# A change to a kernel

A Trainium2 kernel in Tile. Each change is traced through the code before it is run; then its result is given, and at the end why.

## The inputs

From the reference program:

~~~python
D_MODEL = 1024
BATCH = 1
SEQ = 512
DEPTH = 1
D_MIX = D_MODEL
D_ATTN = D_MIX // 2
D_LRU = D_MIX - D_ATTN
HEAD_DIM = 64
N_ATTN_HEADS = D_ATTN // HEAD_DIM
N_LRU_BLOCKS = 8
LRU_BLOCK = D_LRU // N_LRU_BLOCKS
CONV_WIDTH = 4
LRU_C = 8.0
Q_BLOCK = 128
N_GROUPS = 4
EXPERTS_PER_GROUP = 4
N_EXPERTS = N_GROUPS * EXPERTS_PER_GROUP
TOP_K_IN_GROUP = 2
D_EXPERT = D_MODEL // 2
LN_EPS = 1e-5
RMS_EPS = 1e-6
NEG_INF = -1e30
DEEPNORM_ALPHA = (2.0 * DEPTH) ** 0.25
DEEPNORM_BETA = (8.0 * DEPTH) ** -0.25
D_IN = 3 * D_ATTN + N_ATTN_HEADS + 2 * D_LRU
_first_inputs = first_inputs
_narrow_inputs = first_inputs
GRID_W = 64
CTX_LEN = 256
NA_HEADS = 8
NA_WIN_R = 8
NA_WIN_C = 16
GQA_HEADS = 8
GQA_KV_HEADS = 2
ROPE_THETA = 10000.0
N_EXPERTS_2 = 32
TOP_K = 4
D_FF = D_MODEL
SWIGLU_LIMIT = 7.0
SWIGLU_ALPHA = 1.702
EXPERT_BLOCK = 128
NORM_EPS = 1e-6
NA_WIDTH = NA_HEADS * HEAD_DIM
GQA_WIDTH = GQA_HEADS * HEAD_DIM
GQA_KV_WIDTH = GQA_KV_HEADS * HEAD_DIM
def setup_inputs(seed=0):
    out = dict(first_inputs(seed))
    for name, value in second_inputs(seed + 1).items():
        if name != "x":
            out[name + "_2"] = value
    return out
def setup_inputs(seed=0):
    import zlib
    import numpy as np
    out = dict(_drawn_inputs(seed))
    spreads = {}
    factors = {'ctx_2': 6.953,
     'c_ctx_2': 2.818,
     'b_mod_2': 8.0,
     'g_pre_mix_2': 8.0,
     'g_post_mix_2': 8.0,
     'g_pre_ffn_2': 8.0,
     'g_post_ffn_2': 28.038,
     'rpb_2': 51.382,
     'g_qnorm_2': 8.0,
     'g_knorm_2': 8.0,
     'b_router_2': 47.466,
     'b_gu_2': 43.319,
     'b_dn_2': 64.0}
    for name, (base, spread) in spreads.items():
        noise = np.random.default_rng([zlib.crc32(name.encode()), seed]).standard_normal(out[name].shape)
        drawn = base * np.exp(spread * noise) if base else spread * noise
        out[name] = __import__('jax').numpy.asarray(drawn.astype(out[name].dtype))
    for name, factor in factors.items():
        out[name] = (out[name] * factor).astype(out[name].dtype)
    return out
~~~

## The kernel

This version passes the check below. Parts that the changes do not touch are left out, as marked.

~~~python
from contextlib import ExitStack
import itertools
import numpy as np
import concourse.bass as bass
import concourse.tile as tile
from concourse import mybir
from concourse.bass import ds
from concourse.masks import make_identity
F32 = mybir.dt.float32
F32R = mybir.dt.float32r
BF = mybir.dt.bfloat16
I32 = mybir.dt.int32
U32 = mybir.dt.uint32
AF = mybir.ActivationFunctionType
OP = mybir.AluOpType
AX = mybir.AxisListType.X
# ... lines 17 to 25 stand in the diff
SPL = {2: (-11, -10.5, -10, -9.5, -9), 1: (-0.5, -0.5, -0.5, -0.5, -0.5)}
PLAN = {2: (0, 1, 2, 3, 4, 5), 1: (-4, -3, -1, 0, 1, 2)}
# ... lines 28 to 34 stand in the diff
    def run(self):
        tc = self.tc
        with ExitStack() as es:
            self.cp = es.enter_context(tc.tile_pool(name="const", bufs=1))
            self.tiny = es.enter_context(tc.tile_pool(name="tiny", bufs=4))
            self.dp = es.enter_context(tc.tile_pool(name="dram", bufs=1, space=bass.MemoryType.DRAM))
            self.pt = es.enter_context(tc.tile_pool(name="pt", bufs=2, space=bass.MemoryType.PSUM))
            self.px = es.enter_context(tc.tile_pool(name="px", bufs=2, space=bass.MemoryType.PSUM))
            self.lsm = es.enter_context(tc.tile_pool(name="lists", bufs=1))
            self.consts()
            with ExitStack() as early, ExitStack() as late:
                for f in (self.mixer1, self.moe1, self.mixer2, self.moe2):
                    if f == self.moe2:
                        early.close()
                    with ExitStack() as ps:
                        self.ps = ps
                        if f in (self.moe1, self.moe2):
                            self.pm = self.pool("pm", 4, space=bass.MemoryType.PSUM)
                        f()
                    if f == self.mixer1:
                        self.ps = late
                        self.lg = self.pool("late", 1)
                        self.ps = early
                        self.eg = self.pool("early", 1)
    def pool(self, name, bufs, **kw):
        return self.ps.enter_context(self.tc.tile_pool(name=name, bufs=bufs, reuse_waits="tile", **kw))
    def tagged(self, tags):
        pools = {g: self.pool("t" + g, 1) for g in tags}
        r = type("R", (), {})()
        r.tile = lambda shape, dt, name, tag: pools[tag].tile(shape, dt, name=name, tag=tag)
        return r
    def mm(self, out, lhsT, rhs, start, stop):
        self.nc.tensor.matmul(out, lhsT, rhs, start=start, stop=stop)
    def mm3(self, out, ah, al, bh, bl, start, stop):
        self.mm(out, ah, bh, start, False)
        self.mm(out, ah, bl, False, False)
        self.mm(out, al, bh, False, stop)
    def rings(self, n, raw, split, first=True):
        self.wn = n
        if first and raw:
            self.rw = self.pool("raw", raw)
        self.hp = self.pool("hp", split)
        self.lp = self.pool("lp", split)
        if not first:
            self.rw = self.pool("raw", raw)
    def raw(self, src, eng=None):
        t = self.rw.tile([128, self.wn], F32, name="wraw")
        if len(src.shape) == 3:
            v = t[:, :src.shape[1] * src.shape[2]].rearrange("p (k e) -> p k e", k=src.shape[1])
        else:
            v = t[:, :src.shape[1]]
        (eng or self.nc.sync).dma_start(v, src)
        return v
    def raw_halves(self, src):
        ts = [self.raw(src[:, 1024 * a:1024 * a + 1024]) for a in range(2)]
        return [t[:, 512 * a:512 * a + 512] for t in ts for a in range(2)]
    def split(self, v):
        nc = self.nc
        k, e = v.shape[1], v.shape[2]
        h = self.hp.tile([128, 1024], F32R, name="whi")[:, :k * e].rearrange("p (k e) -> p k e", k=k)
        l = self.lp.tile([128, 1024], F32R, name="wlo")[:, :k * e].rearrange("p (k e) -> p k e", k=k)
        nc.scalar.activation(h, v, AF.Copy)
        nc.vector.tensor_sub(l, v, h.bitcast(F32))
        return h, l
    def wload(self, src):
# ... lines 100 to 115 left out
    def rsqrt(self, v, n, eps, scale=1.0):
# ... lines 117 to 119 left out
        ve.tensor_scalar(y0.bitcast(I32), a.bitcast(I32), -0.5, 1597463007.0, op0=OP.mult, op1=OP.add)
# ... lines 121 to 135 left out
    def consts(self):
# ... lines 137 to 145 left out
        jp = cp.tile([128, 128], I32, name="jp")
# ... lines 147 to 151 left out
        self.slots = cp.tile([128, 128], F32, name="slots")
        nc.gpsimd.iota(self.slots, pattern=[[1, 128]], base=0, channel_multiplier=0,
# ... lines 154 to 183 left out
    def load_silu(self, srcs):
        nc, cp = self.nc, self.cp
        s32 = cp.tile([128, 8, 32], F32, name=f"s32_{len(srcs)}")
        for i, s in enumerate(srcs):
# ... lines 188 to 191 left out
            if len(srcs) == 1:
                nc.vector.tensor_copy(s32, sc[:, :, None].to_broadcast([128, 8, 32]))
            else:
                nc.vector.tensor_copy(s32[:, :, 16 * i:16 * i + 16], sc[:, :, None].to_broadcast([128, 8, 16]))
        return s32
    def mod_steps(self, w, b, s32, i, addv, dst, dctx=None, held=True):
        nc = self.nc
        wv = w.rearrange("(p k) e -> p k e", k=8)
        row = self.modp.tile([128, 512], F32, name="modb", tag="mb", bufs=1)
# ... lines 201 to 216 left out
    def mod2_steps(self, i, held=True):
# ... lines 218 to 242 left out
    def mixer1(self):
# ... lines 244 to 248 left out
        sm = self.pool("m1_small", 1)
        pm = self.pmod = self.pool("pm", 4, space=bass.MemoryType.PSUM)
        self.pmod_tag = "pm"
        def mz(src):
            v_ = wk.tile([128, 512], F32, name="mz", tag="P", bufs=7)
# ... lines 254 to 381 left out
        xg = r8.tile([128, 4, 1030], F32, name="xg", tag="B")
# ... lines 383 to 387 left out
        def gelu(b):
            gb = gbT[:, b, :]
            tt = wk.tile([128, 512], F32, name="P", bufs=7)
# ... lines 391 to 447 left out
        sel8 = [wk.tile([128, 4, 128], F32R, name="sel8", tag="PT", bufs=4)[0:8] for _ in range(2)]
        for a in range(2):
            nc.vector.tensor_copy(sel8[a], self.ident[0:8, 4 * a:4 * a + 4, None].to_broadcast([8, 4, 128]))
# ... lines 451 to 465 left out
        def att_scores(T):
# ... lines 467 to 475 left out
            for a in range(2):
# ... lines 477 to 481 left out
                p = wk.tile([128, 512], F32, name="P", bufs=7)
# ... lines 483 to 486 left out
        def att_turn(T):
            i, n = T.i, 128 * (T.i + 1)
            T.pt = []
            for a in range(2):
# ... lines 491 to 493 left out
                v_ = wk.tile([128, 4, 128], F32, name="PT", bufs=4)
                nc.scalar.activation(v_[:, 0:i + 1, :], pt[:, :n].rearrange("p (j q) -> p j q", q=128), AF.Copy)
                T.pt.append(v_)
        def att_out(T):
            i, hc = T.i, T.hc
            if hc == 0:
                o.append([wk.tile([128, 4, 128], F32R, name="oh"), wk.tile([128, 4, 128], F32R, name="ol")])
            oh, ol = o[i]
# ... lines 502 to 506 left out
            T.sq = self.tiny.tile([128, 128], F32, name="sq", bufs=2)
            nc.scalar.activation(T.sq, po[:, 0:128], AF.Square)
            nc.scalar.activation(oh[:, hc, :], po[:, 0:128], AF.Copy, scale=gat[:, hc:hc + 1])
            nc.vector.scalar_tensor_tensor(ol[:, hc, :], po[:, 0:128], gat[:, hc:hc + 1], oh[:, hc, :].bitcast(F32),
# ... lines 511 to 530 left out
        def wout(s, hf):
            es = slice(hf * 512, hf * 512 + 512)
            H, Lo = [], []
            for k0 in (0, 2):
                v_ = self.raw(w_out[s][:, k0:k0 + 2, es])
                m_ = (nc.vector if s else nc.gpsimd).tensor_mul(v_, v_, gtm[:, None, es].to_broadcast([128, 2, 512]))
# ... lines 537 to 545 left out
        z = wk.tile([128, 512], F32, name="zero", tag="P", bufs=7)
        nc.gpsimd.memset(z, 0.0)
        with self.tc.issue_after(self.last_mul.ins):
            for Y in (self.Y1, self.Y2):
                for c in range(5):
                    nc.gpsimd.dma_start(Y[c * 128:(c + 1) * 128, :].rearrange("p (a n) -> p a n", a=2),
                                        z[:, None, :].to_broadcast([128, 2, 512]))
# ... lines 553 to 570 left out
        def tail_mm(c, hf):
# ... lines 572 to 574 left out
            oh, ol = o[c]
            for b in range(4):
                self.mm3(ps, oh[:, b, :], ol[:, b, :], wa[hf][0][b], wa[hf][1][b], b == 0, b == 3)
# ... lines 578 to 644 left out
    def router(self, loads, sm, g, s):
# ... lines 646 to 660 left out
        nc.gpsimd.tensor_mul(sw, R.wr, s[:, :, None].to_broadcast([128, 8, 32]))
        nc.gpsimd.tensor_mul(R.wr, R.wr, g[:, :, None].to_broadcast([128, 8, 32]))
        nc.vector.reduce_sum(two[:, 0, :], sw.rearrange("p k e -> p e k"), axis=AX)
        nc.vector.reduce_sum(two[:, 1, :], R.wr.rearrange("p k e -> p e k"), axis=AX)
        on = sm.tile([128, 128], F32, name="onesf", tag="gg")
# ... lines 666 to 673 left out
    def logits(self, R, c, xT, r, m=None):
# ... lines 675 to 679 left out
        l4 = self.tiny.tile([128, 128], F32, name="l4", bufs=2)
# ... lines 681 to 684 left out
        if m is not None:
            d = self.tiny.tile([128, 32], F32, name="lgm", bufs=2)
# ... lines 687 to 698 left out
    def weights_of(self, E, K, xf, w, sm, tmp):
# ... lines 700 to 702 left out
        oh = tmp.rearrange("p (c k e) -> p c k e", c=4, k=K)
        nc.vector.tensor_tensor(oh, self.slots[:, None, None, 0:E].to_broadcast([128, 4, K, E]),
                                xf[:, :, 0:K, None].to_broadcast([128, 4, K, E]), op=OP.is_equal)
        nc.vector.reduce_sum(mask, oh.rearrange("p c k e -> p c e k"), axis=AX)
        nc.vector.tensor_tensor(oh, oh, w[:, :, :, None].to_broadcast([128, 4, K, E]), op=OP.mult)
        nc.vector.reduce_sum(comb, oh.rearrange("p c k e -> p c e k"), axis=AX)
        return mask, comb
    def lists(self, E, mask, comb):
        nc, sm = self.nc, self.lsm
        L = self.L = type("L", (), {})()
# ... lines 713 to 719 left out
        pc = self.px.tile([128, 512], F32, name="px")
        for c in range(4):
            self.mm(pc[:, 0:E], self.onesb, maskb[:, c, :], c == 0, c == 3)
        pos = L.pos = sm.tile([128, 4, E], F32, name="pos")
        nc.vector.scalar_tensor_tensor(pos, ps[:, 0:4 * E].rearrange("p (c e) -> p c e", c=4), 1.0, mask,
                                       op0=OP.add, op1=OP.mult)
        nc.vector.tensor_scalar(pos, pos, -1.0, None, op0=OP.add)
        L.comb = comb
        aux = L.aux = sm.tile([128, 4, E, 6], BF, name="aux")
        for c in range(4):
            nc.vector.memset(aux[:, c, :, 0:1], 128.0 * c)
        nc.vector.tensor_copy(aux[:, :, :, 1], self.pcol[:, :, None].to_broadcast([128, 4, E]))
        nc.vector.memset(aux[:, :, :, 2:3], 1.0)
        self.w3(aux[:, :, :, 3], aux[:, :, :, 4], aux[:, :, :, 5], comb, [128, 4, E])
        L.pc, L.E = pc, E
        L.cnt = sm.tile([128, E], F32, name="cnt")
        nc.vector.tensor_copy(L.cnt, pc[:, 0:E])
    def plan(self, fixed, pairs):
        nc, sm, L = self.nc, self.esm, self.L
# ... lines 739 to 742 left out
        oh = sm.tile([E, E], F32, name="plano")
        pm = sm.tile([E, E], F32, name="planm")
        kc = sm.tile([E, 2], F32, name="planc")
        io = self.slots[:, 0:E]
        ve.tensor_scalar(kr, L.cnt, 64.0, None, op0=OP.mult)
        ve.tensor_sub(kr, kr, io)
        ve.tensor_scalar(kr[:, 0:fixed], io[:, 0:fixed], -1.0, 1e6, op0=OP.mult, op1=OP.add)
        ve.tensor_mul(oh, kr[0:E, :], self.ident[0:E, 0:E])
        nc.vector.reduce_sum(kc[:, 0:1], oh, axis=AX)
        yield
        ve.tensor_scalar(oh, kr[0:E, :], kc[:, 0:1], None, op0=OP.is_gt)
        nc.vector.reduce_sum(kc[:, 1:2], oh, axis=AX)
        ve.tensor_scalar(pm, self.rank[E][0:E, :], kc[:, 1:2], None, op0=OP.is_equal)
        yield
        for src, col, k in ((L.pos, self.pcol[0:E, :], 0), (L.comb, kc[:, 1:2], 5)):
            ve.tensor_copy(T[:, 4, :], col.to_broadcast([E, 128]))
            ps = self.pt.tile([128, 512], F32, name="pt")
            for c in range(4):
                nc.tensor.transpose(ps[0:E, c * 128:c * 128 + 128], src[:, c, :], self.ident)
            nc.scalar.activation(T[:, 0:4, :], ps[0:E, :].rearrange("p (c q) -> p c q", c=4), AF.Copy)
            yield
            ps = self.pt.tile([128, 512], F32, name="pt")
            for c in range(5):
                self.mm(ps[:, c * E:c * E + E], T[:, c, :], pm if c < 4 or k == 0 else self.ident[0:E, 0:E], True, True)
            nc.scalar.activation(X[:, k:k + 5, :], ps[:, 0:5 * E].rearrange("p (c e) -> p c e", c=5), AF.Copy)
            if k == 0:
                L.ppos, L.ex, L.rk = X[:, 0:4, :], X[:, 4, :], X[:, 9, :]
                L.exi = sm.tile([1, E], I32, name="exi")
                ve.tensor_copy(L.exi, X[0:1, 4, :])
                yield
        L.paux = sm.tile([128, 4, E, 6], BF, name="paux")
        ve.tensor_copy(L.paux[:, :, :, 0:3], L.aux[:, :, :, 0:3])
        self.w3(L.paux[:, :, :, 3], L.paux[:, :, :, 4], L.paux[:, :, :, 5], X[:, 5:9, :], [128, 4, E], ve)
        L.bpos = sm.tile([128, len(pairs), 4], F32, name="bpos")
        for j, p in enumerate(pairs):
            ve.tensor_scalar(L.bpos[:, j, :], L.ppos[:, :, p], -128.0, None, op0=OP.add)
    def overflow(self, fixed, pairs, fewer):
        nc, sm, L = self.nc, self.esm, self.L
        E, cnt, pos = L.E, L.cnt, L.pos
        nb = sm.tile([128, E], F32, name="nb")
        tmp = sm.tile([128, E], F32, name="nbt")
        pr = sm.tile([128, E], F32, name="nbp")
        nc.vector.tensor_scalar(pr, L.rk, fixed + len(pairs) - 0.5, 64.0, op0=OP.is_lt, op1=OP.mult)
        nc.vector.memset(pr[:, 0:fixed], 0.0)
        nc.vector.tensor_scalar(pr, pr, 128.0, None, op0=OP.add)
        for i in range(len(fewer)):
            nc.vector.tensor_scalar(nb, L.rk, E - sum(fewer[i:]) - 0.5, -32.0, op0=OP.is_gt, op1=OP.mult)
            nc.vector.tensor_add(pr, pr, nb)
        nc.vector.tensor_sub(tmp, cnt, pr)
        nc.vector.tensor_scalar(nb, tmp, 0.0, None, op0=OP.is_gt)
        for lim in (128.0, 256.0, 384.0):
            nc.vector.scalar_tensor_tensor(nb, tmp, lim, nb, op0=OP.is_gt, op1=OP.add)
        one = sm.tile([128, E], F32, name="onesE")
        nc.vector.memset(one, 1.0)
        L.end = sm.tile([128, E], F32, name="ovend")
        nc.vector.tensor_tensor_scan(L.end, one, nb, 0.0, op0=OP.mult, op1=OP.add)
        nc.vector.tensor_sub(tmp, L.end, nb)
        ov = L.ov = sm.tile([128, 4, E], F32, name="ov")
        ge = sm.tile([128, 4, E], F32, name="ovge")
        nc.vector.tensor_tensor(ge, pos, pr[:, None, :].to_broadcast([128, 4, E]), op=OP.is_ge)
        nc.vector.scalar_tensor_tensor(tmp, tmp, 128.0, pr, op0=OP.mult, op1=OP.subtract)
        nc.vector.tensor_tensor(ov, pos, tmp[:, None, :].to_broadcast([128, 4, E]), op=OP.add)
        nc.vector.scalar_tensor_tensor(ov, ov, 1.0, ge, op0=OP.add, op1=OP.mult)
        nc.vector.tensor_scalar(ov, ov, -1.0, None, op0=OP.add)
    def w3(self, h, m, l, w, shape, eng=None):
        ve, sm = eng or self.nc.vector, self.lsm
        r = sm.tile(shape, F32, name="w3r" + str(len(shape)))
        ve.tensor_copy(h, w)
# ... lines 811 to 820 stand in the diff
        for c in range(4):
            self.mm(ps[0:oh.shape[2], 0:6], oh[:, c, :], auxcol(c), c == 0, c == 3)
        return ps
    def list_end(self, ps, n=128):
        nc, sm = self.nc, self.esm
        sb = sm.tile([128, 6], F32, name="slsb", bufs=2)[0:n]
        nc.vector.tensor_copy(sb, ps[0:n, 0:6])
        ig = sm.tile([128, 1], I32, name="ig", bufs=4)[0:n]
        isc = sm.tile([128, 1], I32, name="isc", bufs=6)[0:n]
        f = sm.tile([128, 2], F32, name="slf", bufs=2)[0:n]
        w = sm.tile([128, 1], F32, name="slw", bufs=6)[0:n]
        nc.vector.tensor_add(f[:, 0:1], sb[:, 0:1], sb[:, 1:2])
        nc.vector.tensor_copy(ig, f[:, 0:1])
        nc.vector.tensor_scalar(f[:, 1:2], sb[:, 2:3], self.ntrash[0:n], self.trash[0:n], op0=OP.mult, op1=OP.add)
# ... lines 835 to 842 stand in the diff
        low = self.slot_pools(range(self.nraw - 2))
        if nh == 2:
            self.esm = self.pool("e_small", 1)
        self.rings(2048, 0, self.nsplit)
        if nh == 1:
            self.esm = self.pool("e_small", 1)
        self.ex = self.pool("e_x", 2)
        self.ea = self.pool("e_a", 2)
        high = self.slot_pools(range(self.nraw - 2, self.nraw))
        slots = (low + high)
        it = itertools.cycle([slots[i] for i in order])
        self.rw = type("R", (), {})()
        self.rw.tile = lambda shape, dt, name: next(it).tile(shape, dt, name=name)
    def slot_pools(self, r):
        return [self.pool(f"raw{i}", 1) for i in r]
    def mm_block(self, B, ps, xh, xl, h, l, start, stop):
        if not B.dual:
            self.mm3(ps, xh, xl, h, l, start, stop)
        elif stop:
            self.mm(ps[0:64], xh[:, 0:64], l, False, False)
            self.mm(ps, xh, h, False, True)
        else:
            self.mm(ps, xh, h, start, False)
            self.mm(ps[0:64], xh[:, 0:64], l, False, False)
    def x_gather(self, B):
        B.xg = self.ex.tile([128, 1024], F32, name="xg")
        self.nc.gpsimd.indirect_dma_start(out=B.xg[0:B.n, :], out_offset=None, in_=self.U,
                                          in_offset=bass.IndirectOffsetOnAxis(ap=B.ig[:, :1], axis=0))
    def x_turn(self, B, h2):
        n = B.n
        if h2 == 0:
            B.xh = self.ex.tile([128, 8, 128], F32R, name="xh", bufs=3)
            B.xl = None if B.dual or B.col else self.ex.tile([128, 8, 128], F32R, name="xl", bufs=2)
            if B.col:
                B.xf = B.xh.bitcast(F32)
        B.xt = self.pt.tile([128, 512], F32, name="pt")
        for k in range(4):
            self.nc.tensor.transpose(B.xt[:, k * n:k * n + n], B.xg[0:n, 4 * h2 + k:1024:8], self.ident[0:n, 0:n])
    def x_split(self, B, h2):
        nc = self.nc
        d, n = slice(4 * h2, 4 * h2 + 4), B.n
        pv = B.xt[:, 0:4 * n].rearrange("p (k q) -> p k q", k=4)
        if B.col:
            nc.scalar.activation(B.xf[:, d, 0:n], pv, AF.Copy)
            return
        nc.scalar.activation(B.xh[:, d, 0:n], pv, AF.Copy)
        lo = B.xh[:, d, n:2 * n] if B.dual else B.xl[:, d, 0:n]
        nc.vector.tensor_sub(lo, pv, B.xh[:, d, 0:n].bitcast(F32))
    def mm_gu(self, B, hf, kk, s, w, q):
        h, l = w
        if kk == 0 and q == 0:
            B.pg[hf, s] = self.pm.tile([128, 512], F32, name="pm")[0:B.m]
            if B.bias and not B.dual:
                B.bias("gu", B.pg[hf, s], s, hf, True)
        for k in range(2):
            j = 4 * kk + 2 * q + k
            self.mm_block(B, B.pg[hf, s], B.xh[:, j, 0:B.m], B.xl and B.xl[:, j, 0:B.n], h[:, k, :], l[:, k, :],
                          j == 0 and (B.dual or not B.bias), j == 7)
            if B.bias and B.dual and j == 0:
                B.bias("gu", B.pg[hf, s][0:64], s, hf, False)
    def col_gu(self, B, kk, gv, uv, q):
        n = B.n
        if kk == 0 and q == 0:
            B.pg = self.pm.tile([128, 512], F32, name="pm")
        for a in range(2):
# ... lines 908 to 969 left out
    def row_turn(self, B):
        m = 2 * B.n
        B.at = self.pt.tile([128, 512], F32, name="pt")[:, 0:4 * m]
        for j in range(4):
            self.nc.tensor.transpose(B.at[:, j * m:j * m + m], B.b[:, j:512:4], self.ident[0:m, 0:m])
    def row_split(self, B):
        m = 2 * B.n
        ah = self.ea.tile([128, 4, 128], F32R, name="ah").bitcast(F32)[:, :, 0:m]
        self.nc.scalar.activation(ah, B.at.rearrange("p (k q) -> p k q", k=4), AF.Copy, scale=1.0 / 1.702)
        B.ah = [ah[:, :, 0:B.n], ah[:, :, B.n:m]]
# ... lines 980 to 1005 left out
    def act_turn(self, B, hf):
        n = B.n
        B.at = self.pt.tile([128, 512], F32, name="pt")[:, 0:4 * n]
        for j in range(4):
            self.nc.tensor.transpose(B.at[:, j * n:j * n + n], B.b[:, j:512:4], self.ident[0:n, 0:n])
    def act_split(self, B, hf):
        nc, ea = self.nc, self.ea
        ah = ea.tile([128, 4, 128], F32R, name="ah")[:, :, 0:B.m]
        if B.col:
            B.ah[hf] = ah.bitcast(F32)
            nc.scalar.activation(B.ah[hf], B.at.rearrange("p (k q) -> p k q", k=4), AF.Copy)
            return
        al = ah[:, :, 64:128] if B.dual else ea.tile([128, 4, 128], F32R, name="al")[:, :, 0:B.n]
        B.ah[hf], B.al[hf] = ah, al
        ah = ah[:, :, 0:B.n]
        pv = B.at.rearrange("p (k q) -> p k q", k=4)
# ... lines 1022 to 1044 left out
    def y_scatter(self, B):
        nc = self.nc
        o = self.ea.tile([128, 1024], F32, name="eo", bufs=self.neo)[0:B.n]
# ... lines 1048 to 1059 left out
        nc.gpsimd.indirect_dma_start(out=self.Y[:, :], out_offset=bass.IndirectOffsetOnAxis(ap=B.isc[:, :1], axis=0),
                                     in_=o, in_offset=None, compute_op=OP.add)
    def new_block(self, bias, second=False, n=128, dual=False, col=False):
        B = type("B", (), {})()
        B.bias, B.second, B.n, B.pg, B.ah, B.al = bias, second, n, {}, {}, {}
        B.dual, B.col, B.m = dual, col, 128 if dual else n
        return B
    def expert(self, sl, src, nh, bias):
        B = self.new_block(bias)
        B.ig, B.isc, B.w = sl
        self.x_gather(B)
        for h2 in range(2):
            self.x_turn(B, h2)
            self.x_split(B, h2)
        for hf in range(nh):
# ... lines 1075 to 1077 left out
                    for q in range(2):
                        self.mm_gu(B, hf, kk, s, self.split(v[:, 2 * q:2 * q + 2, :]), q)
            for st in range(2):
                self.act(B, hf, st)
            self.act_turn(B, hf)
            self.act_split(B, hf)
            for jj in range(2):
                v = self.raw(src("dn", 0, hf, jj))
                for q in range(2):
                    self.mm_dn(B, hf, jj, self.split(v[:, q:q + 1, :]), q, hf == nh - 1)
        self.y_scatter(B)
    def extra_state(self, E):
        nc, sm, L = self.nc, self.esm, self.L
        le = sm.tile([128, E], F32, name="le")
        ef = sm.tile([128, 1], F32, name="ef", bufs=2)
        ei = sm.tile([1, 1], I32, name="ei", bufs=2)
        nc.vector.tensor_scalar(le, L.end, L.js, None, op0=OP.is_le)
        nc.vector.reduce_sum(ef, le, axis=AX)
        nc.vector.tensor_scalar(ef, ef, float(E - 1), None, op0=OP.min)
        nc.vector.tensor_copy(ei, ef[0:1, :])
        nc.vector.tensor_scalar(L.js, L.js, 1.0, None, op0=OP.add)
        ev = nc.values_load(ei[0:1, 0:1], engines=[ET.SP], min_val=0, max_val=E - 1)
        inr = sm.tile([128, 4, E], F32, name="inr")
        pe = sm.tile([128, 4, E], F32, name="pe")
        pc = sm.tile([128, 4], F32, name="pce", bufs=2)
        wc = sm.tile([128, 4], F32, name="wce")
        nc.vector.tensor_scalar(inr, L.ov, 127.5, None, op0=OP.is_lt)
        nc.vector.scalar_tensor_tensor(pe, L.ov, 1.0, inr, op0=OP.add, op1=OP.mult)
        nc.vector.reduce_max(pc, pe, axis=AX)
        nc.vector.tensor_scalar(pc, pc, -1.0, None, op0=OP.add)
        nc.vector.tensor_scalar(pe, pe, 0.5, None, op0=OP.is_gt)
        nc.vector.tensor_mul(pe, pe, L.comb)
        nc.vector.reduce_sum(wc, pe, axis=AX)
        nc.vector.tensor_scalar(L.ov, L.ov, -128.0, None, op0=OP.add)
        ax = sm.tile([128, 4, 6], BF, name="axe", bufs=2)
        nc.vector.tensor_copy(ax, L.aux[:, :, 0, :])
        self.w3(ax[:, :, 3], ax[:, :, 4], ax[:, :, 5], wc, [128, 4])
        return ev, ef, pc, ax
    def experts(self, E, src_of, nh, bias_of, extra=(), after=None):
        L = self.L
        nc, tc = self.nc, self.tc
        fixed, pairs, lead = FIXED[nh], PAIRS[nh], LEAD[nh]
        size = {b: 96 - 32 * i for i, c in enumerate(SLOTS[nh]) for b in c}
        L.js = self.lsm.tile([128, 1], F32, name="jst")
        nc.vector.memset(L.js, 0.0)
        places = [[self.new_block(None, a > 0, 64 if a else size.get(b, 128), a > 0, {64: 2, 32: 4}.get(size.get(b), 0))
                   for a in range(2 if b in pairs else 1)] for b in range(E)]
        rows = [nh == 2 and places[b][0].col > 0 for b in range(E)]
        src = {}
        seq = []
        for b in range(E + 1):
            if b < E:
                seq += [(b, "gu", 0, kk, s) for kk in range(2) for s in range(2)]
            if b:
                seq += [(b - 1, "dn", hf, 0, jj) for hf in range(0 if rows[b - 1] else nh - 1, nh) for jj in range(2)]
            if nh == 2 and b < E:
                seq += [(b, "gu", 1, kk, s) for kk in range(2) for s in range(2)]
                if not rows[b]:
                    seq += [(b, "dn", 0, 0, jj) for jj in range(2)]
        hooks = {}
        def at(step, f, *a):
            hooks.setdefault(step, []).append((f, a))
        def prep(b, B):
            if bias_of and not B.bias:
                f = bias_of(b) if b < fixed else bias_of(None, L.ex[:, b:b + 1], B.col)
# ... lines 1143 to 1155 stand in the diff
            B.ig, B.isc, B.w = self.list_end(B.ls, B.n)
        plan = self.plan(fixed, pairs)
        for i in PLAN[nh]:
            at(i, next, plan, None)
        at((36, 110)[nh - 1], self.overflow, fixed, pairs, [len(c) for c in SLOTS[nh]])
        for i in (list(range(6, 24)) + list(range(24, 90, 2))) if extra else ():
            at(i, next, extra, None)
# ... lines 1163 to 1177 stand in the diff
                B, end = places[b][0], where[b, "gu", 1][-1]
                for i, f in enumerate(((self.row_act, B, 0), (self.row_act, B, 1), (self.row_turn, B),
                                       (self.row_split, B))):
                    at(end + 1 if b == E - 1 else end + (1, 2, 4, 4.5)[i], *f)
                at(where[b, "dn", 1][-1] + 2, self.y_scatter, B)
                continue
            for B in places[b]:
                o = int(B.second)
                for hf in range(nh):
                    end, dn = where[b, "gu", hf][-1], where[b, "dn", hf][0]
                    if dn == end + 3:
                        for i, f in enumerate(((self.act, B, hf, 0), (self.act, B, hf, 1), (self.act_turn, B, hf),
                                               (self.act_split, B, hf))):
                            at(end + 1 + (min(i, 2) if b == E - 1 else i) / 2, *f)
                        continue
                    at(end + (1 if two and hf else 2 + o), self.act, B, hf, 0)
                    at(end + 3 + o, self.act, B, hf, 1)
                    at(min(end + 5 + o, dn - 1), self.act_turn, B, hf)
                    at(min(end + 5.5 + o, dn - 0.5), self.act_split, B, hf)
                at(where[b, "dn", nh - 1][-1] + ((4, 1)[nh - 1] if B.second else 2), self.y_scatter, B)
        raws, ws = {}, {}
        ahead, nraw = self.nsplit - 1, self.nraw
        def load(i, eng=None):
            if i < len(seq):
                b, what, hf, kk, s = seq[i]
                if b not in src:
                    src[b] = src_of(b if b < fixed else
                                    nc.values_load(L.exi[0:1, b:b + 1], engines=[ET.SP], min_val=0, max_val=E - 1))
                if what == "dn":
                    v = src[b]("dn", 0, hf, s)
                else:
                    v = src[b]("row", 0, 0, 4 * hf + 2 * kk + s) if rows[b] else src[b]("gu", s, hf, kk)
                raws[i] = self.raw(v, eng)
        done, nxt = set(), [nraw]
        def free(*cs):
            done.update(cs)
            while nxt[0] - nraw in done:
                load(nxt[0])
                nxt[0] += 1
        def spl(m):
            i, q = m // 2, m % 2
            if i < len(seq) and not places[seq[i][0]][0].col:
                n = raws[i].shape[1] // 2
                ws[m] = self.split(raws[i][:, n * q:n * q + n, :])
                if q == 1:
                    del raws[i]
                    free(i)
        for i in range(AHEAD[nh]):
            load(i)
        for i in range(AHEAD[nh], nraw):
            at(BEHIND[nh][i - nraw], load, i, nc.gpsimd)
        for m in range(ahead):
            at(SPL[nh][m], spl, m)
        held, last = [], where[E - 1, "gu", nh - 1][-1]
        with tc.manual_schedule():
            for i in range(int(min(hooks)), max(len(seq), int(max(hooks)) + 1)):
                for q in range(2):
                    for f, a in hooks.get(i + q / 2, ()):
                        f(*a)
                    if i < 0:
                        continue
                    held.append(2 * i + q + ahead)
                    while held and not (nh == 2 and i == last):
                        spl(held.pop(0))
                    if i < len(seq):
                        b, what, hf, kk, s = seq[i]
                        B = places[b][0]
                        if rows[b]:
                            if q == 0 and what == "gu":
                                self.row_gu(B, 4 * hf + 2 * kk + s, raws.pop(i))
                            elif q == 0:
                                self.row_dn(B, hf, s, raws.pop(i), hf == 1)
                            else:
                                free(i)
                            continue
                        if B.col:
                            if what == "gu" and s == 1:
                                self.col_gu(B, kk, raws[i - 1], raws[i], q)
                            elif what == "dn" and q == 0:
                                self.row_dn(B, 0, s, raws[i], True)
                            if q == 1 and (what == "dn" or s == 1):
                                free(*((i,) if what == "dn" else (i - 1, i)))
                            continue
                        w = ws.pop(2 * i + q)
                        for B in places[b]:
                            if what == "gu":
                                self.mm_gu(B, hf, kk, s, w, q)
                            else:
                                self.mm_dn(B, hf, s, w, q, hf == nh - 1)
        if after:
            after()
        nli = self.lsm.tile([1, 1], I32, name="nlefti")
        nc.vector.tensor_copy(nli, L.end[0:1, E - 1:E])
# ... lines 1271 to 1277 stand in the diff
        g8 = sm.tile([128, 4, 8], F32, name="g8")
        nc.vector.memset(g8, NEG)
        nc.vector.tensor_copy(g8[:, :, 0:4], lg[:, :, 0:4])
        gm, gx = self.top8(g8, sm, "g")
        d = sm.tile([128, 4, 4], F32, name="gd")
        gw = sm.tile([128, 4, 1], F32, name="gw")
        nc.vector.tensor_tensor(d, g8[:, :, 0:4], gm[:, :, 0:1].to_broadcast([128, 4, 4]), op=OP.subtract)
        nc.scalar.activation(d, d, AF.Exp)
        nc.vector.reduce_sum(gw[:, :, 0], d, axis=AX)
        nc.vector.reciprocal(gw, gw)
        nc.vector.tensor_tensor(d, self.slots[:, None, 0:4].to_broadcast([128, 4, 4]),
                                gx[:, :, 0:1].to_broadcast([128, 4, 4]), op=OP.is_equal)
        nc.vector.tensor_scalar(d, d, -NEG, NEG, op0=OP.mult, op1=OP.add)
        sel = sm.tile([128, 4, 16], F32, name="sel")
        for c in range(4):
            nc.vector.tensor_tensor(sel[:, c, :].rearrange("p (g e) -> p g e", g=4),
                                    lg[:, c, 16:32].rearrange("p (g e) -> p g e", g=4),
                                    d[:, c, :, None].to_broadcast([128, 4, 4]), op=OP.add)
        em, ex = self.top8(sel, sm, "e")
        w = sm.tile([128, 4, 2], F32, name="ew")
        e2 = sm.tile([128, 4, 1], F32, name="e2")
        s2 = sm.tile([128, 4, 1], F32, name="s2")
        nc.vector.tensor_sub(e2, em[:, :, 1:2], em[:, :, 0:1])
        nc.scalar.activation(e2, e2, AF.Exp)
        nc.vector.tensor_scalar(s2, e2, 1.0, None, op0=OP.add)
        nc.vector.reciprocal(s2, s2)
        nc.vector.tensor_mul(w[:, :, 0:1], s2, gw)
        nc.vector.tensor_mul(w[:, :, 1:2], w[:, :, 0:1], e2)
        mask, comb = self.weights_of(16, 2, ex, w, self.lsm, sm.tile([128, 128], F32, name="ohk"))
        self.lists(16, mask, comb)
    def moe1(self):
        t = self.t
        self.moe_pools(1)
        wg = t["w_e_gate"][0]
        wu = t["w_e_up"][0]
        wd = t["w_e_down"][0]
        def src_of(e):
            def src(what, s, hf, kk):
                w = (wg, wu)[s] if what == "gu" else wd
                w = w[e] if isinstance(e, int) else w[ds(e, 1)].rearrange("a r c -> (a r) c")
                if what == "gu":
                    return w.rearrange("(p k) f -> p k f", k=8)[:, 4 * kk:4 * kk + 4, :]
                return w.rearrange("(p j) d -> p j d", j=4)[:, 2 * kk:2 * kk + 2, :]
            return src
        self.U, self.Y = self.U1, self.Y1
        self.experts(16, src_of, 1, None, self.ctx_steps(), self.ctx_load)
    def ctx_steps(self):
        nc, t, eg = self.nc, self.t, self.eg
        V = self.V = type("V", (), {})()
        h1 = eg.tile([128, 2, 1024], F32, name="rows1", tag="H1")
        h2 = eg.tile([128, 2, 1024], F32, name="rows3", tag="H2")
        V.rows = [h1[:, 0, :], h1[:, 1, :], h2[:, 0, :]]
        y = V.y = h2[:, 1, :]
        nc.gpsimd.dma_start(y, t["ctx_2"][0][0:128, :])
        yield
        for nm, src, i in (("gsc", self.mod2, 1), ("sh1", self.mod2, 0), ("gcx", self.modc, 1), ("scx", self.modc, 0),
                           ("gpm", t["g_pre_mix_2"], 0)):
            setattr(V, nm, self.col(src, i, nm))
            yield
        for d, src in zip(V.rows, (self.dap(self.mod1, 5 * 1024, [[1, 1024]]), self.dap(t["ln2_g"], 0, [[1, 1024]]),
                                   self.dap(t["ln2_b"], 0, [[1, 1024]]))):
            self.bcast_row(d, src)
            yield
        V.R2 = self.dp.tile([8, 8, 512], F32, name="R2")
        for r in range(8):
# ... lines 1343 to 1370 left out
        return [p.tile(shape, F32, name=name + str(i), tag="F") for i, p in enumerate((self.lg, self.eg))]
# ... lines 1372 to 1385 left out
    def mixer2(self):
        nc, t = self.nc, self.t
        self.rings(1024, 4, 4)
        sm = self.pool("m2_small", 1)
# ... lines 1390 to 1396 left out
        def w4t(name, *shape):
# ... lines 1398 to 1401 left out
            ax = " ".join("abcd"[:len(shape)])
            return v.rearrange(f"p ({ax}) -> p {ax}", **dict(zip("abcd", shape[:-1])))
# ... lines 1404 to 1439 left out
        def headnorm(src, H, scale=1.0):
            q = w4t("hn", 2, H * 64)
            nc.scalar.activation(q, src, AF.Square)
            s = self.tiny.tile([128, 8], F32, name="hns", bufs=2)[:, 0:2 * H]
            nc.vector.reduce_sum(s, q.rearrange("p c (h e) -> p (c h) e", h=H), axis=AX)
            return self.rsqrt(s, 2 * H, 1e-6 * scale, scale / 64).rearrange("p (c h) -> p c h", c=2)
        def rotated(src, H, tab, cc):
# ... lines 1447 to 1449 left out
            nc.vector.tensor_tensor(a, sv, tb[:, :, 0, None, :].to_broadcast([128, 2, H, 64]), op=OP.mult)
            for o in range(0, 64, 32):
                for d, s_ in ((o, o + 16), (o + 16, o)):
                    nc.vector.tensor_tensor(b[:, :, :, d:d + 16], sv[:, :, :, s_:s_ + 16],
                                            tb[:, :, 1, None, d:d + 16].to_broadcast([128, 2, H, 16]), op=OP.mult)
# ... lines 1455 to 1470 left out
        def kb_ctx(raws):
# ... lines 1472 to 1475 left out
            nc.vector.tensor_tensor(a, ps[:, :, 0:128].rearrange("p c (h e) -> p c h e", h=2),
                                    r[:, :, :, None].to_broadcast([128, 2, 2, 64]), op=OP.mult)
            for d in range(2):
                nc.vector.tensor_tensor(kr[:, :, :, d, :].rearrange("p c h e -> p (c h) e"),
                                        a.rearrange("p c h e -> p (c h) e"),
                                        gk[:, None, :].to_broadcast([128, 4, 64]), op=OP.mult)
            kturn(2, kr)
        def kb_main(W, cc):
# ... lines 1484 to 1487 left out
            for d in range(2):
                nc.vector.tensor_tensor(kr[:, :, :, d, :].rearrange("p c h e -> p (c h) e"),
                                        a.rearrange("p c h e -> p (c h) e"),
                                        r.rearrange("p c h -> p (c h)")[:, :, None].to_broadcast([128, 4, 64]), op=OP.mult)
            kturn(cc, kr)
        def qb_main(W, kv, cc):
# ... lines 1494 to 1497 left out
            nc.vector.tensor_tensor(d, a.rearrange("p c h e -> p (c h) e")[:, :, None, :].to_broadcast([128, 8, 2, 64]),
                                    r.rearrange("p c h -> p (c h)")[:, :, None, None].to_broadcast([128, 8, 2, 64]),
# ... lines 1500 to 1547 left out
        nc.gpsimd.tensor_mul(ck, rope, gg[:, 1, None, :, :].to_broadcast([128, 4, 2, 64]))
        nc.gpsimd.tensor_mul(rope, rope, gg[:, 0, None, :, :].to_broadcast([128, 4, 2, 64]))
# ... lines 1550 to 1595 left out
        oh = eg.tile([128, 4, 512], F32R, name="obh", tag="H1")
        ol = eg.tile([128, 4, 512], F32R, name="obl", tag="H2")
        KB[0][0] = (oh[:, 2, :], ol[:, 2, :])
# ... lines 1599 to 1633 left out
        def soft(S, n, nm, sign):
            su = self.tiny.tile([128, 1], F32, name="su")
            ri = self.tiny.tile([128, 1], F32, name="ri")
            P = pp.tile([128, 768], F32, name="P", tag="P", bufs=3)
# ... lines 1638 to 1641 left out
        def turn(P, n):
            PT = pp.tile([128, 6, 128], F32, name="PT", tag="PT", bufs=2)
# ... lines 1644 to 1672 left out
        def g_out(T):
# ... lines 1674 to 1678 left out
            put(oh[:, 2 * kv + jj, :], ol[:, 2 * kv + jj, :], slice(c * 128, c * 128 + 128), po[:, 0:128])
# ... lines 1680 to 1705 left out
        def n_scores(T):
# ... lines 1707 to 1723 left out
            for a in range(2):
                self.mm(S[:, a, 0:256], self.identb, mkb[:, g, None, :].to_broadcast([128, 8, 32]), False, True)
# ... lines 1726 to 1756 left out
        def branch(br, W, b):
            ps = px.tile([128, 512], F32, name="px")
            bs = slice(b * 128, b * 128 + 128)
            for k in range(4):
                h, l = (oh[:, k, :], ol[:, k, :]) if br else QA(k)
# ... lines 1762 to 1794 left out
        def biases():
            V.bias = self.lg.tile([128, 1536], F32R, name="biasr", tag="F")
            for j in range(3):
                src, n = (t["b_gu_2"][0][:, 512 * j:], 1024) if j < 2 else (t["b_dn_2"][0], 512)
                bs, raw = slice(512 * j, 512 * j + 512), pp.tile([128, 768], F32, name="P", tag="P", bufs=3)[:, 0:512]
# ... lines 1800 to 1900 left out
        nc.vector.tensor_tensor(w, em[:, :, 0:4], em[:, :, 0:1].to_broadcast([128, 4, 4]), op=OP.subtract)
# ... lines 1902 to 1904 left out
        nc.vector.tensor_tensor(w, w, s.to_broadcast([128, 4, 4]), op=OP.mult)
        mask, comb = self.weights_of(32, 4, ex, w, self.lsm, w4t("ohk", 512))
        self.lists(32, mask, comb)
    def moe2(self):
# ... lines 1909 to 1933 left out
        def bias_of(e, ef=None, col=0):
            s_ = self.esm.tile([128, 2, 128], F32R, name="bsel", bufs=4)
            for s in range(2):
                nc.gpsimd.tensor_scalar(s_[:, s, 0:64 if col else 128],
                                        ehalf[:, s:s + 1].to_broadcast([128, 64 if col else 128]),
                                        float(e) if ef is None else ef, None, op0=OP.is_equal)
# ... lines 1940 to 1946 left out
        def after():
            rows.append(self.ea.tile([128, 1024], F32, name="eo", bufs=self.neo))
# ... lines 1949 to 1952 left out
        vs = [self.rw.tile([128, self.wn], F32, name="wraw") for _ in range(4)]
        ys, qs = [v[:, 0:1024] for v in vs], [v[:, 1024:2048] for v in vs]
        d = self.rw.tile([128, self.wn], F32, name="wraw")
# ... lines 1956 to 1981 left out
def _host(inputs):
    pos = np.arange(512)
    freqs = np.float32(10000.0) ** (-np.arange(16, dtype=np.float32) / np.float32(16))
    ang = np.stack([(pos // 64).astype(np.float32)[:, None] * freqs,
                    (pos % 64).astype(np.float32)[:, None] * freqs], 1)
# ... lines 1987 to 1999 left out
    for nh, E, o in ((2, 32, 0), (1, 16, 32)):
        first = tuple(range(FIXED[nh])) + PAIRS[nh]
        fewer = sum(SLOTS[nh], ())
# ... lines 2003 to 2021 left out
~~~

## The check

Each version is built for the chip and then run in the instruction-level simulator with its race detector on. The run must end, and the outputs must be finite and agree with the reference within bounds. A version can fail by a data race, a semaphore race, a deadlock, NaN or inf, wrong values, a read of memory that it has not written, or a refusal by the build. The simulator fills memory that was never written with NaN and refuses most reads of bytes that still belong to an earlier tile. Tile gives a tile its slot at its first write; tiles of one tag take their slots in the order in which the code first writes them, while other ready work may be reordered; a deadlock over slots is found when the kernel is built.

## Change 1, to the kernel above

~~~diff
--- before.py
+++ after.py
@@ -17,9 +17,9 @@
 ET = mybir.EngineType
 ALPHA = 2.0 ** 0.25
 NEG = -1e30
-LEAD = {2: (17, 14, 13, 12, 4, 2), 1: (15, 12, 11, 10, 5, 2)}
+LEAD = {2: (17, 14, 13, 12, 4, 2), 1: (18, 15, 13, 12, 4, 2)}
 FIXED = {2: 2, 1: 2}
-PAIRS = {2: (7, 16), 1: (4, 10)}
+PAIRS = {2: (7, 16), 1: (4, 7)}
 RAW = {2: (7, 8, 1, 3, 0, 4, 5, 6, 2), 1: (0, 1, 2, 3, 4, 5, 6)}
 AHEAD = {2: 6, 1: 4}
 BEHIND = {2: (-11, -11, -11), 1: (-6, -6, -6, -6)}
@@ -28,7 +28,7 @@
 SLOTS = {2: ((3, 5, 10, 14, 19, 21, 23, 26),
              (4, 6, 11, 13, 15, 20, 22, 25, 29, 30),
              (2, 8, 9, 17, 18, 24, 28, 31)),
-         1: ((6, 8, 12, 14, 15), (5, 9), (2, 3, 7, 11))}
+         1: ((9, 10, 13, 14, 15), (6, 11), (2, 3, 5, 8))}
 class Kern:
     def __init__(self, tc, t, out):
         self.tc, self.nc, self.t, self.out = tc, tc.nc, t, out
@@ -811,10 +811,10 @@
         ve.tensor_sub(r, w, h)
         ve.tensor_copy(m, r)
         ve.tensor_sub(l, r, m)
-    def list_hot(self, poscol, eng=None, n=128):
+    def list_hot(self, pos, n=128):
         oh = self.esm.tile([128, 4, 128], BF, name="oh", bufs=2)[:, :, 0:n]
-        for c in range(4):
-            (eng or self.nc.gpsimd).tensor_scalar(oh[:, c, :], self.slots[:, 0:n], poscol(c), None, op0=OP.is_equal)
+        self.nc.vector.tensor_tensor(oh, self.slots[:, None, 0:n].to_broadcast([128, 4, n]),
+                                     pos.to_broadcast([128, 4, n]), op=OP.is_equal)
         return oh
     def list_sum(self, oh, auxcol):
         ps = self.pt.tile([128, 512], F32, name="pt")
@@ -835,8 +835,8 @@
         nc.vector.tensor_add(isc, f[:, 0:1], f[:, 1:2])
         nc.vector.reduce_sum(w, sb[:, 3:6], axis=AX)
         return ig, isc, w
-    def slot_list(self, poscol, auxcol):
-        return self.list_end(self.list_sum(self.list_hot(poscol), auxcol))
+    def slot_list(self, pos, auxcol):
+        return self.list_end(self.list_sum(self.list_hot(pos), auxcol))
     def moe_pools(self, nh):
         self.nraw, self.nsplit, self.neo = (7, 9)[nh - 1], 6, nh
         order = RAW[nh]
@@ -1143,13 +1143,13 @@
                 for A in places[b]:
                     A.bias = f
             if b < fixed:
-                pos, B.aux = (lambda c: L.pos[:, c, b:b + 1]), (lambda c: L.aux[:, c, b, :])
+                pos, B.aux = L.pos[:, :, b:b + 1], (lambda c: L.aux[:, c, b, :])
             elif B.second:
                 j = pairs.index(b)
-                pos, B.aux = (lambda c: L.bpos[:, j, c:c + 1]), (lambda c: L.paux[:, c, b, :])
+                pos, B.aux = L.bpos[:, j, :, None], (lambda c: L.paux[:, c, b, :])
             else:
-                pos, B.aux = (lambda c: L.ppos[:, c, b:b + 1]), (lambda c: L.paux[:, c, b, :])
-            B.oh = self.list_hot(pos, nc.vector if b < fixed else nc.gpsimd, B.n)
+                pos, B.aux = L.ppos[:, :, b:b + 1], (lambda c: L.paux[:, c, b, :])
+            B.oh = self.list_hot(pos, B.n)
         def prep2(B):
             B.ls = self.list_sum(B.oh, B.aux)
         def prep3(B):
@@ -1163,15 +1163,19 @@
         where = {}
         for i, c in enumerate(seq):
             where.setdefault(c[:3], []).append(i)
+        prev = PLAN[nh][-1] - 1
         for b in range(E):
             s0 = where[b, "gu", 0][0]
             for B in places[b][::-1]:
                 two = len(places[b]) > 1
                 o = 2 * nh if B.second else 0
+                p0 = s0 - lead[0] - o
+                if b >= fixed:
+                    prev = p0 = max(p0, prev + 2)
                 for i, f in enumerate(((prep, b, B), (prep2, B), (prep3, B), (self.x_gather, B))):
-                    at(max(s0 - lead[i] - o, PLAN[nh][-1] + 1 + i if b >= fixed else -99), *f)
+                    at(max(s0 - lead[i] - o, p0 + i), *f)
                 for h2 in range(2):
-                    i = max(s0 - lead[4 + h2] - o, PLAN[nh][-1] + 5 + h2 if b >= fixed else -99)
+                    i = max(s0 - lead[4 + h2] - o, p0 + 6 + h2)
                     at(i, self.x_turn, B, h2)
                     at(i + 0.5, self.x_split, B, h2)
             if rows[b]:
@@ -1271,7 +1275,7 @@
         nv = nc.values_load(nli[0:1, 0:1], min_val=0, max_val=48)
         with tc.For_i(0, nv, 1):
             ev, ef, pc, ax = self.extra_state(E)
-            sl = self.slot_list(lambda c: pc[:, c:c + 1], lambda c: ax[:, c, :])
+            sl = self.slot_list(pc[:, :, None], lambda c: ax[:, c, :])
             self.expert(sl, src_of(ev), nh, bias_of(None, ef) if bias_of else None)
     def route1(self, lg, sm):
         nc, t = self.nc, self.t
~~~

### Trace

1. The hunks, in order.
 - LEAD[1] goes from (15,12,11,10,5,2) to (18,15,13,12,4,2); PAIRS[1] from (4,10) to (4,7).
 - SLOTS[1] is redrawn: 96 rows for 9,10,13,14,15; 64 for 6,11; 32 for 2,3,5,8.
 - `list_hot` becomes one VectorE `tensor_tensor` into tag "oh" (bufs=2) in place of four `tensor_scalar` calls.
 - `slot_list` passes an AP instead of a function.
 - `prep` passes `L.pos`, `L.bpos`, `L.ppos` slices.
 - The hook times get `p0` and `prev`; x_turn is held to `p0 + 6 + h2`.
 - The overflow loop passes `pc[:, :, None]`.

2. Tables. With E=16, fixed is 0,1, pairs are 4,7 and SLOTS holds eleven others; only 12 is left, at 128 rows. No number stands twice. Before, 13 was the one left, and the lengths 5, 2, 4 are unchanged, so `overflow`'s `len(c)` thresholds still match. `_host` derives its order from the same tables. Closed.

3. Operands of the new compare. `self.slots[:, None, 0:n]` is [128,1,n], broadcast to [128,4,n]. `L.pos[:, :, b:b+1]` and `L.ppos[:, :, b:b+1]` are [128,4,1]; `L.bpos[:, j, :, None]` and `pc[:, :, None]` are [128,4,1] too. All are SBUF fp32 starting at partition 0, and `weights_of` uses the same broadcast form. The output holds 0 or 1, exact in bf16. `oh[:, c, :]` goes to the same matmul. Legal, with the same values.

4. Are ppos, paux and bpos written before a planned block reads them? PLAN[1] ends at step 2, and `prev` starts at 1. Block 2 gets p0 = max(10-18, 3) = 3. The sixth `next` on plan, at step 2, writes paux and bpos. Closed by `prev + 2`.

5. Step numbers for nh=1. Block 0 takes gu 0-3; each later block b has gu at s0 = 6b-2 for four steps, then dn of b-1 for two. So s0(7)=40, and for every block but the last dn(b) sits at 6b+8, 6b+9. For those blocks `y_scatter` is at 6b+11, and at 6b+13 for a second half.
 - Block 2: prep 3, prep2 4, prep3 5, gather 6, turns 9 and 10. Its first matmul is at 10, after the split at 9.5; the second half splits at 10.5, before kk=1 at 12. Fine.
 - Block 3: 5, 6, 7, 8, turns 12, 14.
 - Block 4 second: 7, 8, 9, 10, turns 16, 18; first: 9, 10, 11, 12, turns 18, 20.
 - Block 5: 11, 13, 15, 16, turns 24, 26.
 - Block 6: 16, 19, 21, 22, turns 30, 32.
 - Block 7 second: 20, 23, 25, 26, turns 34, 36; first: 22, 25, 27, 28, turns 36, 38.
 - Block 8: 28, 31, 33, 34.

6. Tag "oh", two slots, held from prep to prep2. Block 7: 20-23 and 22-25, block 8 28-31: never three. Early, 3-4, 5-6, 7-8 and so on: one at a time. Closed.

7. Tag "xg", two slots, gather to second turn. Block 4 first gathers at 12 while block 3 holds until 14 and block 4 second until 18. Does that hang? The gather waits on the GpSimd queue only, and TensorE reaches step 14 without it. The old times (gather 12, block 3 turn at 14) had the same overlap. Alone it is a stall, yet it means GpSimd can stand still: block 7 first, gather 28, has both slots held by block 6 (until 32) and block 7 second (until 36).

8. Tags "isc" and "w", six slots each in `list_end`, taken at prep3. "isc" is read last by `y_scatter`. Who is live when block 7 first runs prep3 at 27?
 - Block 2 scattered at 23: free.
 - Block 3: scatter at 18+11 = 29: live.
 - Block 4 second (37), block 4 first (35): live.
 - Block 5 (41), block 6 (47), block 7 second (55): live, taken at 15, 21, 25.
 That is six. The write `nc.vector.tensor_add(isc, ...)` of step 27 needs a seventh, so it must wait for block 3's scatter, which the code issues at step 29.

9. Did the old leads meet this? With lead[2]=11 and pairs 4,10, block 4 first took its slot at 11, block 5 at 17, block 6 at 23 just after block 2's scatter registered earlier at 23. The live count peaked at five or less after each such release. For block 10 first at 47, blocks 7, 8, 9 and 10 second were live. The old code stayed within six; the excess is new, from the two-step earlier prep3 and the closer pairs.

10. Can VectorE's wait be met? The body runs under `tc.manual_schedule()`, so the hooks are taken to fix each engine's order. With that order fixed, everything written for VectorE after step 27 stands behind the isc write. Block 3's scatter stands on GpSimd behind the gather of step 28, which needs block 6's `x_turn` of step 32 on TensorE. Could TensorE get there without VectorE? Blocks 3, 5 and 6 are col blocks, whose x_split is ScalarE only, and their gu steps need no split. But block 4 is a paired, non-col block: gu ends at 25, `act` runs at 27, 28 and 29, and `act_turn` at 30 and 31 on TensorE reads `B.b`. The body of `act` is left out; a gate times an up value held in PSUM is elementwise work that GpSimd cannot do, as the skill's PSUM page bars GpSimd from PSUM, so a VectorE part after step 27 is very likely. The evacuation in `y_scatter` at 29 is left out also.

11. The loop is then: VectorE isc write (27) waits for scatter of block 3 (29); that waits behind gather of block 7 first (28); that waits for TensorE's turn of block 6 (32); TensorE's `act_turn` of block 4 (30) waits for VectorE. Block 8 at prep3 33 meets the same full ring: 4 second, 4 first (35), 5, 6 and both halves of 7 are live, and the free one comes two steps later.

12. nh=2: LEAD[2] is unchanged; block 2 moves from p0 5 to 6 (old floor 6 likewise), and blocks are 12 steps apart. No new excess.

13. Weighing. The compare itself, the tables and the early hooks hold. The seven live "isc" tiles in six slots at step 27 follow from printed numbers; the closing of the cycle rests on a fixed engine order and on VectorE work in `act`. The forecast is a slot deadlock found while building moe1.

Verdict before the run: it deadlocks (chance of passing: 24 in 100).

### Result

The version deadlocked.

~~~text
DeadlockException: Deadlock detected!
Tile aux_11961 (needed by I-11962, InstMemset from kernel.py::730) is waiting for a slot of tag 'aux' (without tag= or offset=, a tile's tag is its name) of pool 'lists' (bufs=1); all of that tag's slots are held by aux_3393.
Tile jst_12046 (needed by I-12047, InstMemset from kernel.py::1122) is waiting for a slot of tag 'jst' (without tag= or offset=, a tile's tag is its name) of pool 'lists' (bufs=1); all of that tag's slots are held by jst_3466.
Tile isc_4476 (needed by I-4482, InstTensorTensor from kernel.py::835) is waiting for a slot of tag 'isc' (without tag= or offset=, a tile's tag is its name) of pool 'e_small' (bufs=6); all of that tag's slots are held by isc_3851, isc_3931, isc_3983, isc_4106, isc_4242, isc_4404.
Tile xg_4526 (needed by I-4529, InstDMACopy from kernel.py::869) is waiting for a slot of tag 'xg' (without tag= or offset=, a tile's tag is its name) of pool 'e_x' (bufs=2); all of that tag's slots are held by xg_4280, xg_4459.
Tile bt0_8542 (needed by I-8544, InstDMACopy from kernel.py::1615) is waiting for a slot of tag 'F' of pool 'late' (bufs=1); all of that tag's slots are held by ctx0_4321.
Tile bt1_8543 (needed by I-8560, InstDMACopy from kernel.py::1615) is waiting for a slot of tag 'F' of pool 'early' (bufs=1); all of that tag's slots are held by ctx1_4322.
Tile wraw_4607 (needed by I-4608, InstDMACopy from kernel.py::86) is waiting for a slot of tag 'wraw' (without tag= or offset=, a tile's tag is its name) of pool 'raw2' (bufs=1); all of that tag's slots are held by wraw_4276.
If the tiles on a line above must be live at the same time, raise bufs= for their tag or give some of them another tag.
  line 2022, in kernel: with _tile.TileContext(nc) as tc:
~~~

## Trying a fix

Step 8 found it: `isc_4476` is block 7 first's tile, and the six listed holders are blocks 3, 4 (both), 5, 6 and 7 second. `xg_4526` stands behind `xg_4280` and `xg_4459`, as step 11 says. `LEAD[1]` must put prep3 and the gather after the releasing scatter.

~~~diff
--- before.py
+++ after.py
@@ -18,5 +18,5 @@
 ALPHA = 2.0 ** 0.25
 NEG = -1e30
-LEAD = {2: (17, 14, 13, 12, 4, 2), 1: (18, 15, 13, 12, 4, 2)}
+LEAD = {2: (17, 14, 13, 12, 4, 2), 1: (18, 13, 11, 10, 4, 2)}
 FIXED = {2: 2, 1: 2}
 PAIRS = {2: (7, 16), 1: (4, 7)}
~~~

Block 7 first now takes isc at 29, after block 3's scatter registered earlier in that step; block 8 at 35 follows block 4 first's. The peak is six, for w too. Moving prep2 with prep3 keeps each list's pt slot to two steps; oh peaks at two. The gather at 30 still waits for block 6's turn at 32, a shorter wait without block 4's acts behind it. Left-out GpSimd work there is the main risk. Chance of passing: 79 in 100.

The patched version passed the check.

The run confirms that the deadlock is gone; it does not show that all three moved leads were needed, and the patch was not run on a chip. It is a cure that gives up the earlier `prep3` and gather, back at 11 and 10, and runs `prep2` later, at 13. "must put" is too strong: a seventh slot for `isc` and `slw` in `list_end` would meet the same count. The forecast's risk guessed at left-out lines, and its count for `slw` rests on them too, since no printed line reads `B.w`.

## Why change 1 failed

The rule, from the message: a tile waits for its slot while every slot of its tag is held.

Before the change the leads and the pairs kept the count to five: `prep3` stood 11 steps ahead, by when the next old scatter was already written, and pair 10 ran long after pair 4. The earlier `prep3` and the nearer pair together exceed the slots. With each engine's instructions in written order, printed lines close the cycle. The `isc` write at 27 holds up `list_hot` of block 8 (28) on VectorE, so `list_sum` of block 8 (31) holds up block 6's `x_turn` (32) on TensorE. That turn must free `xg` for block 7 first's gather (28), and block 3's scatter (29) stands behind that gather on GpSimd.

On a chip. The build stops while the instructions are being ordered, so no program exists and nothing reaches a chip.

The trace in hindsight. The verdict was right. Step 8 decided it, and steps 9 and 11 hold in their counts.

Step 5 is false in "Its first matmul is at 10": block 2 is a col block, whose `col_gu` runs only where `s == 1`, so its first gu matmul is at 11, which only adds room. Step 12 is false in "blocks are 12 steps apart" as a general statement: for nh=2 block 1 starts 10 steps after block 0, which does not change its conclusion.

Steps 10 and 11 rested on the left-out body of `act` for the closing edge. Step 13 is false in that the closing rests on VectorE work in `act`: the printed `list_hot` and `list_sum` of block 8 close the cycle without it. Step 8 is false in the tag name "w": the tile is named `slw`, and that name is its tag. Step 7's `xg` wait shows as a line of the message; the patched version keeps a shorter one, from 30 to 32, and passes.

To carry over. When prefetch leads or the choice of paired blocks change in a manually ordered schedule, count the tiles of each tag live from first write to last reader (`isc` from `prep3` to `y_scatter`) against `bufs` at every step. A count above `bufs` is only a wait where the releasing use can run without the waiting write, as for the patched `xg` gather at 30; it is a deadlock where that use stands behind the waiting write.
